# A change to a kernel

A Trainium2 kernel in Tile. Each change is traced through the code before it is run; then its result is given, and at the end why.

## The inputs

From the reference program:

~~~python
D_MODEL = 1024
BATCH = 1
SEQ = 1024
DEPTH = 1
SSM_WIDTH = D_MODEL // 2
SSM_GROUP_CH = 16
SSM_GROUPS = SSM_WIDTH // SSM_GROUP_CH
SSM_STATE = 64
SGU_WIDTH = D_MODEL // 2
SGU_HEADS = 8
SGU_HEAD_DIM = SGU_WIDTH // SGU_HEADS
SGU_CHUNK = 128
IN_WIDTH = SSM_WIDTH + 2 * SGU_WIDTH
N_GROUPS = 4
EXPERTS_PER_GROUP = 8
N_EXPERTS = N_GROUPS * EXPERTS_PER_GROUP
TOP_K = 2
D_FF_EXPERT = D_MODEL // 2
EXPERT_BLOCK = 128
RMS_EPS = 1e-6
LN_EPS = 1e-5
kernel_name = "hybrid_s5_sgu_hmoe_block"
_first_inputs = setup_inputs
_narrow_inputs = setup_inputs
~~~

The reference program's inputs, by name, type and shape:

~~~text
x: float32 [1, 1024, 1024]
c: float32 [1, 1024]
w_ada: float32 [1, 1024, 6144]
b_ada: float32 [1, 6144]
norm1_g: float32 [1, 1024]
w_in: float32 [1, 1024, 1536]
w_gate: float32 [1, 1024, 2048]
b_gate: float32 [1, 2048]
ssm_a_re: float32 [1, 32, 64]
ssm_a_im: float32 [1, 32, 64]
ssm_b_re: float32 [1, 32, 64, 16]
ssm_b_im: float32 [1, 32, 64, 16]
ssm_c_re: float32 [1, 32, 16, 64]
ssm_c_im: float32 [1, 32, 16, 64]
ssm_d: float32 [1, 32, 16]
ssm_log_step: float32 [1, 32]
w_glu: float32 [1, 512, 512]
b_glu: float32 [1, 512]
sgu_ln_g: float32 [1, 512]
sgu_ln_b: float32 [1, 512]
sgu_w: float32 [1, 8, 128, 128]
sgu_b: float32 [1, 8, 128]
w_branch_a: float32 [1, 512, 1024]
w_branch_b: float32 [1, 512, 1024]
w_out: float32 [1, 1024, 1024]
norm2_g: float32 [1, 1024]
w_router_group: float32 [1, 1024, 4]
b_router_group: float32 [1, 4]
w_router_expert: float32 [1, 4, 1024, 8]
b_router_expert: float32 [1, 4, 8]
w1: float32 [1, 32, 1024, 512]
w3: float32 [1, 32, 1024, 512]
w2: float32 [1, 32, 512, 1024]
norm_f_g: float32 [1024]
~~~

## The kernel

This version passes the check below. Parts that the changes do not touch are left out, as marked.

~~~python
import math
from contextlib import ExitStack
import concourse.bass as bass
import concourse.tile as tile
from concourse import mybir
from concourse._compat import with_exitstack
from concourse.masks import make_identity
F32 = mybir.dt.float32
F32R = mybir.dt.float32r
BF16 = mybir.dt.bfloat16
I32 = mybir.dt.int32
U32 = mybir.dt.uint32
AF = mybir.ActivationFunctionType
OP = mybir.AluOpType
AX = mybir.AxisListType
PSUM = bass.MemoryType.PSUM
DRAM = bass.MemoryType.DRAM
P = 128
NT = 1024
DM = 1024
KD = DM // P
NJ = 8
CH = 128
NPAIR = 16
NSTATE = 64
HCH = 16
GB = 8
NBLK = 4
# ... lines 29 to 35 left out
NW2 = 4
NPART = 3
NONE = 4 * NT
TWO_PI = 2.0 * math.pi
ROUND = 12582912.0
@with_exitstack
def hybrid_block(ctx: ExitStack, tc: tile.TileContext, ins, out, dbg=None):
    nc = tc.nc
    V, A, G, T = nc.vector, nc.scalar, nc.gpsimd, nc.tensor
# ... lines 45 to 52 left out
    def k16(nm, shape, dt=F32):
        return pool.tile([P] + shape, dt, name=name(nm), tag="k16", bufs=N16)
    def k4(nm, shape, dt=F32):
        return pool.tile([P] + shape, dt, name=name(nm), tag="k4", bufs=N4)
    def const(nm, shape, dt=F32):
        return pool.tile(shape, dt, name=nm, tag=nm, bufs=1)
    def tmp(nm, shape, dt=F32, bufs=2):
        return pool.tile(shape, dt, name=name(nm), tag=nm, bufs=bufs)
    def ps_mm():
        return psum.tile([P, 512], F32, name=name("mm"), tag="mm", bufs=4)
    def ps_aux():
        return psum.tile([P, 512], F32, name=name("aux"), tag="aux", bufs=4)
    def tt(o, a, b, op, eng=V):
        eng.tensor_tensor(out=o, in0=a, in1=b, op=op)
    def stt(o, a, s, b, op0, op1, **kw):
        V.scalar_tensor_tensor(out=o, in0=a, scalar=s, in1=b, op0=op0, op1=op1, **kw)
    def ts(o, a, s1, s2=None, op0=OP.mult, op1=None, eng=V):
        if op1 is None:
            eng.tensor_scalar(out=o, in0=a, scalar1=s1, scalar2=None, op0=op0)
        else:
            eng.tensor_scalar(out=o, in0=a, scalar1=s1, scalar2=s2, op0=op0, op1=op1)
    def show(nm, ap):
        if dbg and nm in dbg:
            nc.sync.dma_start(out=dbg[nm], in_=ap)
    def act_copy(o, a):
        A.activation(out=o, in_=a, func=AF.Copy)
    def split(raw, hi, lo):
        A.activation(out=hi, in_=raw, func=AF.Copy)
        tt(lo, raw, hi.bitcast(F32), OP.subtract)
    def mm3(ps, lh, ll, rh, rl, first, last):
        T.matmul(out=ps, lhsT=lh, rhs=rh, start=first, stop=False)
        T.matmul(out=ps, lhsT=lh, rhs=rl, start=False, stop=False)
        T.matmul(out=ps, lhsT=ll, rhs=rh, start=False, stop=last)
# ... lines 86 to 89 left out
        V.tensor_scalar(out=yi, in0=a.bitcast(I32), scalar1=1, scalar2=None, op0=OP.arith_shift_right)
        V.tensor_scalar(out=yi, in0=yi, scalar1=-1.0, scalar2=float(0x5F3759DF), op0=OP.mult, op1=OP.add)
# ... lines 92 to 99 left out
    class Weight:
# ... lines 101 to 103 left out
        def load(self):
            if self.raw is None:
                self.raw = k4("wraw", self.shape)
                for view, src in self.sources:
                    nc.sync.dma_start(out=view(self.raw), in_=src)
        def split(self):
            if self.parts is None:
                self.load()
                if self.make:
                    self.parts = self.make()
                else:
                    self.parts = k4("wh", self.shape, F32R), k4("wl", self.shape, F32R)
                split(self.raw, *self.parts)
# ... lines 117 to 120 left out
    def cols(src, k0, nk, n0, n, make=None):
# ... lines 122 to 125 left out
    side = []
    starts = {}
    def pump():
        for g in list(side):
            if next(g, StopIteration) is StopIteration:
                side.remove(g)
    def run_units(n_load, n_split):
        late = None
        for i, (weights, pe, evac, ahead) in enumerate(units):
            for u in units[i:i + n_load + 1]:
                for w in u[0]:
                    w.load()
            if late:
                late()
            for u in units[i:i + n_split + 1]:
                for w in u[0]:
                    w.split()
            if ahead:
                ahead()
            side.extend(starts.pop(i, []))
            pump()
            pe()
            late = evac
        if late:
            late()
# ... lines 151 to 166 stand in the diff
    for nm, src, n in (("c", ins["c"][0], 8), ("g1", ins["norm1_g"][0], 8), ("b1", ins["b_ada"][0, 0:2 * DM], 16),
                       ("bg", ins["b_gate"][0], 16), ("bglu", ins["b_glu"][0], 4), ("lng", ins["sgu_ln_g"][0], 4),
                       ("dsk", ins["ssm_d"][0].rearrange("g h -> (g h)"), 4)):
        nc.scalar.dma_start(out=vrow[at:at + n, :], in_=src.rearrange("(k p) -> k p", p=P))
# ... lines 171 to 185 stand in the diff
        wa[b] = k16("wada", [KD, 2, 256])
        for s in range(2):
            n0 = s * DM + b * 256
# ... lines 189 to 194 stand in the diff
    V.tensor_copy(out=vcol[:, 0:nrow], in_=vps[:, 0:nrow])
    def col(nm, i=0, n=1):
        return vcol[:, rows[nm][0] + i:rows[nm][0] + i + n]
    csig = const("csig", [P, 8])
# ... lines 199 to 279 stand in the diff
        n = 1
        for s in shape:
            n *= s
        def view(t):
            t = t[:, :n]
            if len(shape) == 2:
                return t.rearrange("p (a b) -> p a b", a=shape[0])
            if len(shape) == 3:
                return t.rearrange("p (a b c) -> p a b c", a=shape[0], b=shape[1])
            return t
        u, w = view(u), view(w)
        tt(u, a_im, b_im, OP.mult, eng)
        tt(w, a_re, b_im, OP.mult, eng)
        tt(o_re, a_re, b_re, OP.mult, eng)
        tt(o_im, a_im, b_re, OP.mult, eng)
        tt(o_re, o_re, u, OP.add if conj_b else OP.subtract, eng)
# ... lines 296 to 377 stand in the diff
        tt(u, a_im, b_im, OP.mult, eng)
        tt(w, a_re, b_im, OP.mult, eng)
        tt(o_re, a_re, b_re, OP.mult, eng)
        tt(o_im, a_im, b_re, OP.mult, eng)
        tt(o_re, o_re, u, OP.subtract, eng)
        tt(o_im, o_im, w, OP.add, eng)
    tabs = {}
# ... lines 385 to 390 stand in the diff
              rv_re[:, r4, :, None].to_broadcast(S4), rv_im[:, r4, :, None].to_broadcast(S4),
              fb_re[:, r4, None, :].to_broadcast(S4), fb_im[:, r4, None, :].to_broadcast(S4), V)
        wre = tb[:, 2048:2560].rearrange("p (r i h) -> p r i h", r=4, i=8)
        wni = tb[:, 2560:3072].rearrange("p (r i h) -> p r i h", r=4, i=8)
        cmul4(wre, wni, pw_re[:, r4, 1:9, None].to_broadcast(S4), pw_im[:, r4, 1:9, None].to_broadcast(S4),
              ct_re[:, r4, None, :].to_broadcast(S4), ct_im[:, r4, None, :].to_broadcast(S4), G)
        ts(wni, wni, -1.0, None, eng=G)
        rre = tb[:, 3072:3584].rearrange("p (r a b) -> p r a b", r=4, a=8)
        rim = tb[:, 3584:4096].rearrange("p (r a b) -> p r a b", r=4, a=8)
        cmul4(rre, rim, rh_re[:, r4, :, None].to_broadcast(S4), rh_im[:, r4, :, None].to_broadcast(S4),
              rl_re[:, r4, None, :].to_broadcast(S4), rl_im[:, r4, None, :].to_broadcast(S4), G)
        yield
        ps = [ps_aux(), ps_aux()]
# ... lines 404 to 416 left out
        kpf = tmp("w2", [P, 512], bufs=NW2)[:, 0:240]
        kp = kpf.rearrange("p (q h) -> p q h", h=HCH)
        V.memset(kp[:, 8:15, :], 0.0)
        V.tensor_copy(out=kp[:, 0:8, :], in_=kps[:, 0:P].rearrange("p (j h) -> p j h", j=8))
        stt(kp[:, 7, :], mask16, col("dsk", b), kp[:, 7, :], OP.mult, OP.add)
        yield
        ps = [ps_aux(), ps_aux()]
        for i in range(8):
            T.transpose(ps[i // 4][:, i % 4 * P:(i % 4 + 1) * P], kpf[:, (7 - i) * HCH:(7 - i) * HCH + P], ident)
        yield
        tv = tb[:, 1024:2048].rearrange("p (g i h) -> p g i h", g=GB, i=8)
        for hf in range(2):
            act_copy(tv[:, :, hf * 4:hf * 4 + 4, :], ps[hf].rearrange("p (i g h) -> p g i h", i=4, g=GB))
# ... lines 430 to 443 stand in the diff
        for j in range(4 * h, 4 * h + 4):
            ts(xt[j], xt[j], rs1[:, j:j + 1], None)
        for k in range(KD):
            ps = ps_aux()
            for i in range(4):
                T.transpose(ps[:, i * P:(i + 1) * P], xt[4 * h + i][:, k * P:(k + 1) * P], ident)
            o = xht[k][:, h * 512:(h + 1) * 512]
            if k % 2:
# ... lines 452 to 462 stand in the diff
            za.extend(k4("za", [GB, 8, HCH]) for _ in range(NBLK))
        for b in range(NBLK):
            V.tensor_copy(out=za[b][:, :, j, :], in_=ps[:, b * P:(b + 1) * P].rearrange("p (g h) -> p g h", g=GB))
# ... lines 466 to 506 stand in the diff
    def za_unit(j):
        def pe():
            za_ps[j] = ps_mm()
            for k in range(KD):
                za_mm(za_ps[j], j, k)
        unit([], pe, lambda: za_read(j, za_ps[j]))
    for j in range(NA, NJ):
        za_unit(j)
    yt = {}
    def ssm(b):
        tb = tabs[b]
        ps = [ps_aux(), ps_aux()]
# ... lines 519 to 522 left out
        for hf in range(2):
# ... lines 524 to 526 left out
        for w in range(2):
            for g in range(GB):
                t_, r = g % 2, g // 2
                T.matmul(out=sps[w][64 * t_:64 * t_ + 64, r * P:(r + 1) * P],
                         lhsT=tb[:, w * 512 + g * 64:w * 512 + (g + 1) * 64], rhs=ut[:, g, :],
                         start=True, stop=True, tile_position=(0, 64 * t_))
        yield
        rre, rim = tb[:, 3072:3584], tb[:, 3584:4096]
        gr = k4("gr", [2, 512])
        t1_ = tmp("w2", [P, 512], bufs=NW2)
        t2_ = tmp("w2", [P, 512], bufs=NW2)
        tt(gr[:, 0], sps[0], rre, OP.mult)
        tt(t1_, sps[1], rim, OP.mult)
        tt(gr[:, 1], sps[1], rre, OP.mult)
        tt(t2_, sps[0], rim, OP.mult)
        tt(gr[:, 0], gr[:, 0], t1_, OP.subtract)
        tt(gr[:, 1], gr[:, 1], t2_, OP.add)
# ... lines 544 to 550 stand in the diff
        G.memset(hs[:, :, :, 0:1], 0.0)
        def s4(ap):
            return ap.rearrange("p (r c) -> p r c", r=4)[:, :, 0:P - 1]
        u1 = tmp("w2", [P, 512], bufs=NW2)
        u2 = tmp("w2", [P, 512], bufs=NW2)
        ho_re, ho_im = hs[:, 0, :, 1:P], hs[:, 1, :, 1:P]
        tt(s4(u1), s4(gr[:, 1]), s4(rim), OP.mult, G)
        tt(ho_re, s4(gr[:, 0]), s4(rre), OP.mult, G)
        tt(ho_re, ho_re, s4(u1), OP.add, G)
        tt(s4(u2), s4(gr[:, 0]), s4(rim), OP.mult, G)
        tt(ho_im, s4(gr[:, 1]), s4(rre), OP.mult, G)
        tt(ho_im, ho_im, s4(u2), OP.subtract, G)
        yield
        yield
        ps = [ps_aux(), ps_aux()]
        for t_ in range(2):
            sl = slice(64 * t_, 64 * t_ + 64)
# ... lines 568 to 576 left out
        for t_ in range(2):
# ... lines 578 to 584 left out
        for hf in range(2):
# ... lines 586 to 589 left out
    def gate_units(d, s):
        w = cols(wgate, 0, KD, s * DM + d * P, P)
        box = {}
        def half(hf):
            sl = slice(hf * 512, (hf + 1) * 512)
            def pe():
                box[hf] = ps_mm()
                for k in range(KD):
                    mm3(box[hf], w.hi(k), w.lo(k), xh(k, sl), xl(k, sl), k == 0, k == KD - 1)
            def evac():
                if hf == 0:
                    box["g"] = k4("gate", [NT])
                A.activation(out=box["g"][:, sl], in_=box[hf], func=AF.Sigmoid, bias=col("bg", 8 * s + d))
                if hf == 1:
                    nc.gpsimd.dma_start(out=gdram[s][d], in_=box["g"])
            unit([w], pe, evac)
        half(0)
        half(1)
    first_gate = len(units)
# ... lines 609 to 613 left out
    def sgu_tables():
        wsr = k4("wsr", [8, P])
        nc.sync.dma_start(out=wsr, in_=ins["sgu_w"][0].rearrange("h t s -> t h s"))
        lnb = k4("lnb", [512])
        nc.sync.dma_start(out=lnb, in_=ins["sgu_ln_b"][0].rearrange("(o n) -> o n", o=1).to_broadcast([P, 512]))
        for t_ in range(2):
            nc.sync.dma_start(out=bias2[64 * t_:64 * t_ + 64],
                              in_=ins["sgu_b"][0].rearrange("(a t) s -> t a s", t=2)[t_:t_ + 1].to_broadcast([64, 4, P]))
        yield
        G.affine_select(out=wsr, in_=wsr, pattern=[[0, 8], [-1, P]], compare_op=OP.is_ge, fill=0.0, base=0, channel_multiplier=1)
        yield
        ps = [ps_aux(), ps_aux()]
        for h in range(8):
            T.transpose(ps[h // 4][:, h % 4 * P:(h % 4 + 1) * P], wsr[:, h, :], ident)
        yield
        wst = sg["wst"] = k4("wst", [8, P])
        for hf in range(2):
            act_copy(wst[:, hf * 4:hf * 4 + 4].rearrange("p h t -> p (h t)"), ps[hf])
        yield
        ps = ps_aux()
        for ct in range(4):
            for t_ in range(2):
                h = 2 * ct + t_
                T.matmul(out=ps[64 * t_:64 * t_ + 64, ct * P:(ct + 1) * P], lhsT=lnb[:, h * 64:(h + 1) * 64],
                         rhs=wst[:, h, :], start=True, stop=True, tile_position=(0, 64 * t_))
        yield
        tt(bias2, bias2, ps.rearrange("p (a t) -> p a t", a=4), OP.add)
    def sgu_mix(m, zps):
        sl = slice(m * P, (m + 1) * P)
        if m == 0:
            sg["mixed"] = k16("mixed", [4, NT])
        mixed = sg["mixed"]
        zv = tmp("w2", [P, 512], bufs=NW2)
        A.activation(out=zv, in_=zps, func=AF.Gelu_apprx_tanh)
        st = tmp("bst", [P, 6])
        V.bn_stats(out=st, in_=zv)
        mv = tmp("bmv", [P, 2])
        V.bn_aggr(out=mv, in_=st)
        rs = tmp("rsv", [P, 1])
        ts(mv[:, 1:2], mv[:, 1:2], LN_EPS, None, OP.add)
# ... lines 654 to 659 stand in the diff
                h = 2 * ct + t_
                T.matmul(out=mx[64 * t_:64 * t_ + 64, ct * P:(ct + 1) * P], lhsT=zv[:, h * 64:(h + 1) * 64],
                         rhs=sg["wst"][:, h, :], start=True, stop=True, tile_position=(0, 64 * t_))
        yield
        for ct in range(4):
            stt(mixed[:, ct, sl], mx[:, ct * P:(ct + 1) * P], col("lng", ct), bias2[:, ct], OP.mult, OP.add)
    wv = [cols(w_in, 2 * q, 2, 1024, 512) for q in range(4)]
    def zv_unit(m):
        sl = slice(m * P, (m + 1) * P)
        box = {}
        def pe():
            box[0] = ps_mm()
            for k in range(KD):
# ... lines 673 to 678 left out
    first_zv = len(units)
# ... lines 680 to 682 left out
    def zu_units(ct):
        w = cols(w_in, 0, KD, 512 + ct * P, P)
        def half(hf):
            sl = slice(hf * 512, (hf + 1) * 512)
            box = {}
            def pe():
                box[0] = ps_mm()
                for k in range(KD):
                    mm3(box[0], w.hi(k), w.lo(k), xh(k, sl), xl(k, sl), k == 0, k == KD - 1)
            def evac():
                if hf == 0:
                    ybh.append(k4("ybh", [NT], F32R))
                    ybl.append(k4("ybl", [NT], F32R))
                ug = tmp("w2", [P, 512], bufs=NW2)
                A.activation(out=ug, in_=box[0], func=AF.Gelu_apprx_tanh)
# ... lines 698 to 708 stand in the diff
        for b in range(NBLK):
            ytp[b] = k4("ytl", [NT], F32R)
            split(yt[b], ytp["h"][:, b], ytp[b])
            yield
    wglu = [cols(ins["w_glu"][0], 2 * q, 2, 0, 512) for q in range(2)]
    yap = []
    def glu_unit(ct, hf):
        sl = slice(hf * 512, (hf + 1) * 512)
        cw = slice(ct * P, (ct + 1) * P)
# ... lines 718 to 734 left out
    for ct in range(4):
        for hf in range(2):
# ... lines 737 to 748 left out
    def branch_units(d):
# ... lines 750 to 756 left out
        def pe(s, hf):
            sl = slice(hf * 512, (hf + 1) * 512)
# ... lines 759 to 763 left out
        def evac(s, hf):
            if not mg:
                mg.extend(k16("mg", [KD, 512]) for _ in range(2))
            sl = slice(hf * 512, (hf + 1) * 512)
# ... lines 768 to 796 left out
    def mod_rows(which):
        for i in which:
# ... lines 799 to 820 left out
            pss = [ps_aux(), ps_aux()]
            for q in range(4):
                T.matmul(out=pss[q // 2][:, q % 2 * 256:(q % 2 + 1) * 256], lhsT=ident[:, 32 * q:32 * q + 1].to_broadcast([P, P]),
                         rhs=m[:, 0:256], start=True, stop=True)
            if i == 4:
                n2 = bcast_row(ins["norm2_g"][0], "n2g")
            yield
            for h in range(2):
                act_copy(o[:, h * 512:(h + 1) * 512], pss[h])
            if i == 4:
                stt(o, o, 1.0, n2, OP.add, OP.mult)
    def bcast_row(src, nm):
        t = k4(nm, [DM])
# ... lines 834 to 865 stand in the diff
        t = k4("h", [DM])
        nc.sync.dma_start(out=t, in_=x[j * P:(j + 1) * P, :])
        hres.append(t)
    def small(nm, n=1, dt=F32):
        return tmp("r_" + nm, [P, n], dt)
    def first_max(vals, n, nm):
        m = small(nm + "m")
        V.tensor_reduce(out=m, in_=vals, axis=AX.X, op=OP.max)
        e = small(nm + "e", 8)[:, :n]
        ts(e, vals, m, None, OP.is_equal)
        stt(e, e, -8.0, iota8[:, :n], OP.mult, OP.add)
        ix = small(nm + "i")
        V.tensor_reduce(out=ix, in_=e, axis=AX.X, op=OP.min)
# ... lines 879 to 881 left out
    def route(j):
        sl = slice(j * P, (j + 1) * P)
        h = hres[j]
        xn2 = k4("xn2", [DM])
        sq = tmp("sq", [P, 1])
        A.activation(out=xn2, in_=h, func=AF.Square, accum_out=sq)
# ... lines 888 to 898 left out
        for hf in range(2):
# ... lines 900 to 911 left out
        A.activation(out=ex4, in_=L[:, 0:4], func=AF.Exp, bias=ngm, accum_out=gs)
# ... lines 913 to 915 left out
        V.tensor_reduce(out=s8, in_=pr_.rearrange("p g e -> p e g"), axis=AX.X, op=OP.add)
# ... lines 917 to 920 left out
        ex = small("ex")
        tt(ex, m2, m1, OP.subtract)
        A.activation(out=ex, in_=ex, func=AF.Exp)
# ... lines 924 to 929 left out
        V.reciprocal(out=pg, in_=gs)
        dn = small("dn")
        ts(dn, ex, 1.0, None, OP.add)
        V.reciprocal(out=dn, in_=dn)
        rv = tmp("r_rv", [P, 2, 2], I32)
        V.tensor_copy(out=rv[:, :, 0], in_=rowid[:, j])
# ... lines 936 to 940 left out
        T.matmul(out=pps_[:, 0:NEXP], lhsT=before, rhs=mb, start=True, stop=False)
        T.matmul(out=pps_[:, 0:NEXP], lhsT=ones, rhs=cum, start=False, stop=True)
# ... lines 943 to 989 left out
    wx = {}
    for j in range(2, NJ):
        for n in range(2):
            unit([], lambda j=j, n=n: out_mm(j, n, range(KD)), lambda j=j, n=n: out_read(j, n),
# ... lines 994 to 1006 stand in the diff
    cps_ = ps_aux()
    T.matmul(out=cps_[:, 0:NEXP], lhsT=ones, rhs=cum, start=True, stop=True)
    thr = const("thr", [P, 7])
    ts(thr, iota[:, 0:7], float(P), float(P), OP.mult, OP.add)
    over = const("over", [P, NEXP, 7])
    cnt = const("cnt", [P, NEXP])
    def overflow():
        V.tensor_copy(out=cnt, in_=cps_[:, 0:NEXP])
        tt(over, cnt[:, :, None].to_broadcast([P, NEXP, 7]), thr[:, None, :].to_broadcast([P, NEXP, 7]), OP.is_gt)
        V.tensor_reduce(out=cnt, in_=over, axis=AX.X, op=OP.add)
        ts(nxi[:, 0:NEXP], cnt, 1.0, None, OP.add)
        V.tensor_reduce(out=anyo, in_=cnt, axis=AX.X, op=OP.max)
        ts(nxi[:, NEXP:NEXP + 1], anyo, 1.0, float(NEXP), OP.min, OP.mult)
# ... lines 1020 to 1024 left out
    V.tensor_copy(out=yidx, in_=tb_[:, :, 0])
# ... lines 1026 to 1042 left out
        G.indirect_dma_start(out=xg, out_offset=None, in_=xrows[:, :],
                             in_offset=bass.IndirectOffsetOnAxis(ap=xi, axis=0),
                             bounds_check=NT - 1, oob_is_err=False)
# ... lines 1046 to 1061 left out
        A.activation(out=hid, in_=hp[0], func=AF.Silu)
# ... lines 1063 to 1082 left out
        return G.indirect_dma_start(out=ybuf[:, :], out_offset=bass.IndirectOffsetOnAxis(ap=yi, axis=0),
                                    in_=yo, in_offset=None, bounds_check=2 * NT - 1, oob_is_err=False)
# ... lines 1085 to 1137 left out
    for _ in range(N16):
# ... lines 1139 to 1143 left out
    for hf in range(2):
        x_turn(xg[0], *xt_[0], hf)
    overflow()
    for at, (nm, e, i) in enumerate(stream):
# ... lines 1148 to 1199 left out
    for j in range(NJ):
        sl = slice(j * P, (j + 1) * P)
# ... lines 1202 to 1204 left out
        sq = tmp("sq", [P, 1])
        oo = k4("oo", [DM])
        A.activation(out=oo, in_=h, func=AF.Square, accum_out=sq)
# ... lines 1208 to 1217 left out
def kernel(**inputs):
# ... lines 1219 to 1225 left out
    for nm in _INS:
        a = _np.ascontiguousarray(inputs[nm])
        arrays[f"in_{nm}"] = a
        args[nm] = nc.dram_tensor(f"in_{nm}", a.shape, _mybir.dt.from_np(a.dtype), kind="ExternalInput").ap()
# ... lines 1230 to 1234 left out
~~~

## The check

Each version is built for the chip and then run in the instruction-level simulator with its race detector on. The run must end, and the outputs must be finite and agree with the reference within bounds. A version can fail by a data race, a semaphore race, a deadlock, NaN or inf, wrong values, a read of memory that it has not written, or a refusal by the build. The simulator fills memory that was never written with NaN and refuses most reads of bytes that still belong to an earlier tile. Tile gives a tile its slot at its first write; tiles of one tag take their slots in the order in which the code first writes them, while other ready work may be reordered; a deadlock over slots is found when the kernel is built.

## Change 1, to the kernel above

~~~diff
--- before.py
+++ after.py
@@ -151,16 +151,8 @@
     ctx.enter_context(tc.manual_schedule())
     ident = const("ident", [P, P])
     make_identity(nc, ident)
-    xt = []
-    for j in range(NJ):
-        t = k4("x", [DM])
-        nc.sync.dma_start(out=t, in_=x[j * P:(j + 1) * P, :])
-        xt.append(t)
-    prow = k4("prow", [3, P])[0:16]
-    nc.scalar.dma_start(out=prow[:, 0, :], in_=ins["ssm_a_re"][0].rearrange("(r t) n -> r (t n)", t=2))
-    nc.scalar.dma_start(out=prow[:, 1, :], in_=ins["ssm_a_im"][0].rearrange("(r t) n -> r (t n)", t=2))
-    lstep = const("lstep", [16, 2])
-    nc.scalar.dma_start(out=lstep, in_=ins["ssm_log_step"][0].rearrange("(r t) -> r t", t=2))
+    mask16 = const("mask16", [P, HCH])
+    V.tensor_reduce(out=mask16, in_=ident.rearrange("p (g h) -> p h g", h=HCH), axis=AX.X, op=OP.add)
     vrow = k4("vrow", [P])[0:64]
     rows = {}
     at = 0
@@ -171,15 +163,11 @@
         rows[nm] = (at, n)
         at += n
     nrow = at
-    pq = k4("pq", [4, NPAIR, HCH])
-    br, bi, ct_re, ct_im = (pq[:, i] for i in range(4))
-    for t_, src in ((br, ins["ssm_b_re"][0]), (bi, ins["ssm_b_im"][0])):
-        for s in range(2):
-            nc.gpsimd.dma_start(out=t_[s * 64:(s + 1) * 64], in_=src.rearrange("(r t) n h -> t n r h", t=2)[s])
-    cc = k4("cc", [2, NBLK, 2, NSTATE])
-    for w, src in enumerate((ins["ssm_c_re"][0], ins["ssm_c_im"][0])):
-        for s in range(2):
-            nc.gpsimd.dma_start(out=cc[:, w, :, s, :], in_=src.rearrange("(b g) h n -> (g h) b n", b=NBLK))
+    prow = k4("prow", [3, P])[0:16]
+    lstep = const("lstep", [16, 2])
+    nc.scalar.dma_start(out=lstep, in_=ins["ssm_log_step"][0].rearrange("(r t) -> r t", t=2))
+    nc.scalar.dma_start(out=prow[:, 0, :], in_=ins["ssm_a_re"][0].rearrange("(r t) n -> r (t n)", t=2))
+    nc.scalar.dma_start(out=prow[:, 1, :], in_=ins["ssm_a_im"][0].rearrange("(r t) n -> r (t n)", t=2))
     wada = ins["w_ada"][0]
     wa = {}
     def load_mod(b):
@@ -189,6 +177,21 @@
             nc.sync.dma_start(out=wa[b][:, :, s, :], in_=wada[:, n0:n0 + 256].rearrange("(k p) n -> p k n", p=P))
     w_in = ins["w_in"][0]
     wz = [cols(w_in, 2 * q, 2, 0, 512) for q in range(4)]
+    xt = [k4("x", [DM]) for _ in range(NJ)]
+    def load_x(h):
+        for j in range(4 * h, 4 * h + 4):
+            nc.sync.dma_start(out=xt[j], in_=x[j * P:(j + 1) * P, :])
+    load_x(0)
+    load_mod(0)
+    load_x(1)
+    load_mod(1)
+    wz[0].load()
+    load_mod(2)
+    wz[1].load()
+    load_mod(3)
+    pq = k4("pq", [4, NPAIR, HCH])
+    br, bi, ct_re, ct_im = (pq[:, i] for i in range(4))
+    cc = k4("cc", [2, NBLK, 2, NSTATE])
     vps = ps_aux()
     T.transpose(vps[:, 0:nrow], vrow[0:nrow, :], ident[0:nrow, 0:nrow])
     vcol = const("vcol", [P, 64])
@@ -199,81 +202,7 @@
     A.activation(out=csig, in_=col("c", 0, 8), func=AF.Sigmoid)
     cact = const("cact", [P, 8])
     tt(cact, csig, col("c", 0, 8), OP.mult)
-    spt = k4("sp", [64, 16])
-    spn = [0]
-    def sm(nm):
-        spn[0] += 1
-        return spt[:, spn[0] - 1]
-    def vexp(o, a, n, p):
-        k, r, q, e, m = (sm("ex")[:p, :n] for _ in range(5))
-        e = e.bitcast(I32)
-        ts(m, a, -87.3, None, OP.is_ge)
-        ts(r, a, -87.3, 89.0, OP.max, OP.min)
-        ts(k, r, 1.4426950408889634, ROUND, OP.mult, OP.add)
-        ts(k, k, -ROUND, None, OP.add)
-        stt(r, k, -0.693359375, r, OP.mult, OP.add)
-        stt(r, k, 2.12194440e-4, r, OP.mult, OP.add)
-        ts(q, r, 1.0 / 5040, None)
-        for c in (1.0 / 720, 1.0 / 120, 1.0 / 24, 1.0 / 6, 0.5, 1.0):
-            stt(q, q, c, r, OP.add, OP.mult)
-        ts(q, q, 1.0, None, OP.add)
-        ts(e, k, 127.0, 8388608.0, OP.add, OP.mult)
-        tt(q, q, m, OP.mult)
-        tt(o, q, e.bitcast(F32), OP.mult)
-    dt2 = const("dt2", [16, 2])
-    vexp(dt2, lstep, 2, 16)
-    V.tensor_copy(out=prow[:, 2, :].rearrange("r (t n) -> r t n", t=2),
-                  in_=dt2[:, :, None].to_broadcast([16, 2, NSTATE]))
-    pps = ps_aux()
-    for i in range(3):
-        T.transpose(pps[:, i * 16:(i + 1) * 16], prow[:, i, :], ident[0:16, 0:16])
-    par = const("par", [P, 3, 16])
-    V.tensor_copy(out=par.rearrange("p a r -> p (a r)"), in_=pps[:, 0:48])
-    lam_re = sm("lr")
-    ts(lam_re, par[:, 0, :], -1e-4, None, OP.min)
-    lam_im = par[:, 1, :]
-    dtq = par[:, 2, :]
-    xr = sm("xr")
-    tt(xr, lam_re, dtq, OP.mult)
-    mag = sm("mag")
-    vexp(mag, xr, 16, P)
-    th = sm("th")
-    tt(th, lam_im, dtq, OP.mult)
-    kk = sm("kk")
-    ts(kk, th, 1.0 / TWO_PI, ROUND, OP.mult, OP.add)
-    ts(kk, kk, -ROUND, None, OP.add)
-    c1 = 6.28125
-    c2 = 0.00193500518798828125
-    c3 = TWO_PI - c1 - c2
-    for cst in (c1, c2, c3):
-        stt(th, kk, -cst, th, OP.mult, OP.add)
-    ts(th, th, 0.25, None)
-    z = sm("z")
-    tt(z, th, th, OP.mult)
-    sn = sm("sn")
-    cs = sm("cs")
-    ts(sn, z, 1.0 / 362880, None)
-    for c in (-1.0 / 5040, 1.0 / 120, -1.0 / 6):
-        stt(sn, sn, c, z, OP.add, OP.mult)
-    stt(sn, sn, 1.0, th, OP.add, OP.mult)
-    ts(cs, z, -1.0 / 3628800, None)
-    for c in (1.0 / 40320, -1.0 / 720, 1.0 / 24, -0.5):
-        stt(cs, cs, c, z, OP.add, OP.mult)
-    ts(cs, cs, 1.0, None, OP.add)
-    t0 = sm("t0")
-    t1 = sm("t1")
-    for _ in range(2):
-        tt(t0, sn, sn, OP.mult)
-        stt(sn, sn, 2.0, cs, OP.mult, OP.mult)
-        ts(cs, t0, -2.0, 1.0, OP.mult, OP.add)
-    pp = k4("pp", [50, NPAIR])
-    def pslice(o, n):
-        return pp[:, o:o + n].rearrange("p n r -> p (n r)").rearrange("p (r n) -> p r n", n=n)
-    pw_re, pw_im, rv_re, rv_im, rh_re, rh_im = (pslice(o, n) for o, n in ((0, 9), (9, 9), (18, 8), (26, 8), (34, 8), (42, 8)))
-    V.memset(pw_re[:, :, 0], 1.0)
-    V.memset(pw_im[:, :, 0], 0.0)
-    tt(pw_re[:, :, 1], mag, cs, OP.mult)
-    tt(pw_im[:, :, 1], mag, sn, OP.mult)
+    S = {}
     def cmul(o_re, o_im, a_re, a_im, b_re, b_im, shape, eng=V, conj_b=False, nm="cm"):
         u = tmp("w2", [P, 512], bufs=NW2)
         w = tmp("w2", [P, 512], bufs=NW2)
@@ -296,82 +225,176 @@
         tt(o_im, o_im, w, OP.subtract if conj_b else OP.add, eng)
     def bc(ap, n):
         return ap.to_broadcast([P, NPAIR, n])
-    for lo_, n in ((1, 1), (2, 2), (4, 4)):
-        cmul(pw_re[:, :, lo_ + 1:lo_ + 1 + n], pw_im[:, :, lo_ + 1:lo_ + 1 + n],
-             pw_re[:, :, 1:1 + n], pw_im[:, :, 1:1 + n],
-             bc(pw_re[:, :, lo_:lo_ + 1], n), bc(pw_im[:, :, lo_:lo_ + 1], n), [NPAIR, n])
-    for j in range(8):
-        V.tensor_copy(out=rv_re[:, :, j], in_=pw_re[:, :, 7 - j])
-        V.tensor_copy(out=rv_im[:, :, j], in_=pw_im[:, :, 7 - j])
-    den = sm("den")
-    tt(den, lam_re, lam_re, OP.mult)
-    tt(t0, lam_im, lam_im, OP.mult)
-    tt(den, den, t0, OP.add)
-    V.reciprocal(out=den, in_=den)
-    nr = sm("nr")
-    ts(nr, pw_re[:, :, 1], -1.0, None, OP.add)
-    f_re = sm("f_re")
-    f_im = sm("f_im")
-    ai1 = pw_im[:, :, 1]
-    tt(f_re, nr, lam_re, OP.mult)
-    tt(t0, ai1, lam_im, OP.mult)
-    tt(f_re, f_re, t0, OP.add)
-    tt(f_re, f_re, den, OP.mult)
-    tt(f_im, ai1, lam_re, OP.mult)
-    tt(t0, nr, lam_im, OP.mult)
-    tt(f_im, f_im, t0, OP.subtract)
-    tt(f_im, f_im, den, OP.mult)
-    pr = k4("pr", [4, NPAIR, HCH])
-    fb_re, fb_im, rl_re, rl_im = (pr[:, i] for i in range(4))
-    cmul(fb_re, fb_im, br, bi, bc(f_re[:, :, None], HCH), bc(f_im[:, :, None], HCH), [NPAIR, HCH])
-    mag8 = sm("mag8")
-    tt(mag8, mag, mag, OP.mult)
-    tt(mag8, mag8, mag8, OP.mult)
-    tt(mag8, mag8, mag8, OP.mult)
-    ph = k4("ph", [2, NPAIR, 10])
-    ph_re, ph_im = ph[:, 0], ph[:, 1]
-    def unit_phase(re, im):
-        tt(t0, re, re, OP.mult)
-        tt(t1, im, im, OP.mult)
-        tt(t0, t0, t1, OP.add)
-        ts(t0, t0, -0.5, 1.5, OP.mult, OP.add)
-        tt(re, re, t0, OP.mult)
-        tt(im, im, t0, OP.mult)
-    V.tensor_copy(out=ph_re[:, :, 0], in_=cs)
-    ts(ph_im[:, :, 0], sn, -1.0, None)
-    unit_phase(ph_re[:, :, 0], ph_im[:, :, 0])
-    for l in range(9):
-        a_re, a_im = ph_re[:, :, l], ph_im[:, :, l]
-        o_re, o_im = ph_re[:, :, l + 1], ph_im[:, :, l + 1]
-        tt(t0, a_im, a_im, OP.mult)
-        tt(o_re, a_re, a_re, OP.mult)
-        tt(o_re, o_re, t0, OP.subtract)
-        stt(o_im, a_re, 2.0, a_im, OP.mult, OP.mult)
-        unit_phase(o_re, o_im)
-    for re, im, base, lv in ((rl_re, rl_im, 3, 4), (rh_re, rh_im, 7, 3)):
-        V.memset(re[:, :, 0], 1.0)
-        V.memset(im[:, :, 0], 0.0)
-        for l in range(lv):
-            n = 1 << l
-            cmul(re[:, :, n:2 * n], im[:, :, n:2 * n], re[:, :, 0:n], im[:, :, 0:n],
-                 bc(ph_re[:, :, base + l:base + l + 1], n), bc(ph_im[:, :, base + l:base + l + 1], n), [NPAIR, n])
-    cb = k4("cb", [2, NPAIR, 2, HCH])
-    cb_re, cb_in = cb[:, 0], cb[:, 1]
-    G.memset(cb_re, 0.0)
-    G.memset(cb_in, 0.0)
-    for w, ct in enumerate((ct_re, ct_im)):
-        cps = ps_aux()
-        for b in range(NBLK):
-            T.transpose(cps[:, b * P:(b + 1) * P], cc[:, w, b].rearrange("p s n -> p (s n)"), ident)
-        cv = cps.rearrange("p (r t h) -> p r t h", t=2, h=HCH)
+    def ssm_params():
+        spt = k4("sp", [64, 16])
+        spn = [0]
+        def sm(nm):
+            spn[0] += 1
+            return spt[:, spn[0] - 1]
+        def vexp(o, a, n, p):
+            k, r, q, e, m = (sm("ex")[:p, :n] for _ in range(5))
+            e = e.bitcast(I32)
+            ts(m, a, -87.3, None, OP.is_ge)
+            ts(r, a, -87.3, 89.0, OP.max, OP.min)
+            ts(k, r, 1.4426950408889634, ROUND, OP.mult, OP.add)
+            ts(k, k, -ROUND, None, OP.add)
+            stt(r, k, -0.693359375, r, OP.mult, OP.add)
+            stt(r, k, 2.12194440e-4, r, OP.mult, OP.add)
+            ts(q, r, 1.0 / 5040, None)
+            for c in (1.0 / 720, 1.0 / 120, 1.0 / 24, 1.0 / 6, 0.5, 1.0):
+                stt(q, q, c, r, OP.add, OP.mult)
+            ts(q, q, 1.0, None, OP.add)
+            ts(e, k, 127.0, 8388608.0, OP.add, OP.mult)
+            tt(q, q, m, OP.mult)
+            tt(o, q, e.bitcast(F32), OP.mult)
+        yield
+        dt2 = const("dt2", [16, 2])
+        vexp(dt2, lstep, 2, 16)
+        yield
+        V.tensor_copy(out=prow[:, 2, :].rearrange("r (t n) -> r t n", t=2),
+                      in_=dt2[:, :, None].to_broadcast([16, 2, NSTATE]))
+        pps = ps_aux()
+        for i in range(3):
+            T.transpose(pps[:, i * 16:(i + 1) * 16], prow[:, i, :], ident[0:16, 0:16])
+        par = const("par", [P, 3, 16])
+        V.tensor_copy(out=par.rearrange("p a r -> p (a r)"), in_=pps[:, 0:48])
+        yield
+        lam_re = sm("lr")
+        ts(lam_re, par[:, 0, :], -1e-4, None, OP.min)
+        lam_im = par[:, 1, :]
+        dtq = par[:, 2, :]
+        xr = sm("xr")
+        tt(xr, lam_re, dtq, OP.mult)
+        mag = sm("mag")
+        vexp(mag, xr, 16, P)
+        yield
+        th = sm("th")
+        tt(th, lam_im, dtq, OP.mult)
+        kk = sm("kk")
+        ts(kk, th, 1.0 / TWO_PI, ROUND, OP.mult, OP.add)
+        ts(kk, kk, -ROUND, None, OP.add)
+        c1 = 6.28125
+        c2 = 0.00193500518798828125
+        c3 = TWO_PI - c1 - c2
+        for cst in (c1, c2, c3):
+            stt(th, kk, -cst, th, OP.mult, OP.add)
+        ts(th, th, 0.25, None)
+        yield
+        z = sm("z")
+        tt(z, th, th, OP.mult)
+        sn = sm("sn")
+        cs = sm("cs")
+        ts(sn, z, 1.0 / 362880, None)
+        for c in (-1.0 / 5040, 1.0 / 120, -1.0 / 6):
+            stt(sn, sn, c, z, OP.add, OP.mult)
+        stt(sn, sn, 1.0, th, OP.add, OP.mult)
+        ts(cs, z, -1.0 / 3628800, None)
+        for c in (1.0 / 40320, -1.0 / 720, 1.0 / 24, -0.5):
+            stt(cs, cs, c, z, OP.add, OP.mult)
+        ts(cs, cs, 1.0, None, OP.add)
+        yield
+        t0 = sm("t0")
+        t1 = sm("t1")
+        for _ in range(2):
+            tt(t0, sn, sn, OP.mult)
+            stt(sn, sn, 2.0, cs, OP.mult, OP.mult)
+            ts(cs, t0, -2.0, 1.0, OP.mult, OP.add)
+        yield
+        pp = k4("pp", [50, NPAIR])
+        def pslice(o, n):
+            return pp[:, o:o + n].rearrange("p n r -> p (n r)").rearrange("p (r n) -> p r n", n=n)
+        pw_re, pw_im, rv_re, rv_im, rh_re, rh_im = (pslice(o, n) for o, n in ((0, 9), (9, 9), (18, 8), (26, 8), (34, 8), (42, 8)))
+        V.memset(pw_re[:, :, 0], 1.0)
+        V.memset(pw_im[:, :, 0], 0.0)
+        tt(pw_re[:, :, 1], mag, cs, OP.mult)
+        tt(pw_im[:, :, 1], mag, sn, OP.mult)
+        for lo_, n in ((1, 1), (2, 2), (4, 4)):
+            cmul(pw_re[:, :, lo_ + 1:lo_ + 1 + n], pw_im[:, :, lo_ + 1:lo_ + 1 + n],
+                 pw_re[:, :, 1:1 + n], pw_im[:, :, 1:1 + n],
+                 bc(pw_re[:, :, lo_:lo_ + 1], n), bc(pw_im[:, :, lo_:lo_ + 1], n), [NPAIR, n])
+            if n != 2:
+                yield
+        for j in range(8):
+            V.tensor_copy(out=rv_re[:, :, j], in_=pw_re[:, :, 7 - j])
+            V.tensor_copy(out=rv_im[:, :, j], in_=pw_im[:, :, 7 - j])
+            if j == 7:
+                yield
+        den = sm("den")
+        tt(den, lam_re, lam_re, OP.mult)
+        tt(t0, lam_im, lam_im, OP.mult)
+        tt(den, den, t0, OP.add)
+        V.reciprocal(out=den, in_=den)
+        nr = sm("nr")
+        ts(nr, pw_re[:, :, 1], -1.0, None, OP.add)
+        f_re = sm("f_re")
+        f_im = sm("f_im")
+        ai1 = pw_im[:, :, 1]
+        tt(f_re, nr, lam_re, OP.mult)
+        tt(t0, ai1, lam_im, OP.mult)
+        tt(f_re, f_re, t0, OP.add)
+        tt(f_re, f_re, den, OP.mult)
+        tt(f_im, ai1, lam_re, OP.mult)
+        tt(t0, nr, lam_im, OP.mult)
+        tt(f_im, f_im, t0, OP.subtract)
+        tt(f_im, f_im, den, OP.mult)
+        yield
+        pr = k4("pr", [4, NPAIR, HCH])
+        fb_re, fb_im, rl_re, rl_im = (pr[:, i] for i in range(4))
+        cmul(fb_re, fb_im, br, bi, bc(f_re[:, :, None], HCH), bc(f_im[:, :, None], HCH), [NPAIR, HCH])
+        yield
+        mag8 = sm("mag8")
+        tt(mag8, mag, mag, OP.mult)
+        tt(mag8, mag8, mag8, OP.mult)
+        tt(mag8, mag8, mag8, OP.mult)
+        ph = k4("ph", [2, NPAIR, 10])
+        ph_re, ph_im = ph[:, 0], ph[:, 1]
+        def unit_phase(re, im):
+            tt(t0, re, re, OP.mult)
+            tt(t1, im, im, OP.mult)
+            tt(t0, t0, t1, OP.add)
+            ts(t0, t0, -0.5, 1.5, OP.mult, OP.add)
+            tt(re, re, t0, OP.mult)
+            tt(im, im, t0, OP.mult)
+        V.tensor_copy(out=ph_re[:, :, 0], in_=cs)
+        ts(ph_im[:, :, 0], sn, -1.0, None)
+        unit_phase(ph_re[:, :, 0], ph_im[:, :, 0])
+        for l in range(9):
+            a_re, a_im = ph_re[:, :, l], ph_im[:, :, l]
+            o_re, o_im = ph_re[:, :, l + 1], ph_im[:, :, l + 1]
+            tt(t0, a_im, a_im, OP.mult)
+            tt(o_re, a_re, a_re, OP.mult)
+            tt(o_re, o_re, t0, OP.subtract)
+            stt(o_im, a_re, 2.0, a_im, OP.mult, OP.mult)
+            if l in (1, 3, 5, 7, 8):
+                unit_phase(o_re, o_im)
+                yield
+        for re, im, base, lv in ((rl_re, rl_im, 3, 4), (rh_re, rh_im, 7, 3)):
+            V.memset(re[:, :, 0], 1.0)
+            V.memset(im[:, :, 0], 0.0)
+            for l in range(lv):
+                n = 1 << l
+                cmul(re[:, :, n:2 * n], im[:, :, n:2 * n], re[:, :, 0:n], im[:, :, 0:n],
+                     bc(ph_re[:, :, base + l:base + l + 1], n), bc(ph_im[:, :, base + l:base + l + 1], n), [NPAIR, n])
+                if l % 2:
+                    yield
+        cb = k4("cb", [2, NPAIR, 2, HCH])
+        cb_re, cb_in = cb[:, 0], cb[:, 1]
+        G.memset(cb_re, 0.0)
+        G.memset(cb_in, 0.0)
+        for w, ct in enumerate((ct_re, ct_im)):
+            cps = ps_aux()
+            for b in range(NBLK):
+                T.transpose(cps[:, b * P:(b + 1) * P], cc[:, w, b].rearrange("p s n -> p (s n)"), ident)
+            cv = cps.rearrange("p (r t h) -> p r t h", t=2, h=HCH)
+            for s in range(2):
+                V.tensor_copy(out=ct[s * 64:(s + 1) * 64], in_=cv[s * 64:(s + 1) * 64, :, s, :])
+            yield
         for s in range(2):
-            V.tensor_copy(out=ct[s * 64:(s + 1) * 64], in_=cv[s * 64:(s + 1) * 64, :, s, :])
-    for s in range(2):
-        sl = slice(s * 64, (s + 1) * 64)
-        V.tensor_copy(out=cb_re[sl, :, s, :], in_=ct_re[sl])
-        ts(cb_in[sl, :, s, :], ct_im[sl], -1.0, None)
-    mask16 = const("mask16", [P, HCH])
-    V.tensor_reduce(out=mask16, in_=ident.rearrange("p (g h) -> p h g", h=HCH), axis=AX.X, op=OP.add)
+            sl = slice(s * 64, (s + 1) * 64)
+            V.tensor_copy(out=cb_re[sl, :, s, :], in_=ct_re[sl])
+            ts(cb_in[sl, :, s, :], ct_im[sl], -1.0, None)
+        S.update(pw=(pw_re, pw_im), rv=(rv_re, rv_im), rh=(rh_re, rh_im), fb=(fb_re, fb_im), rl=(rl_re, rl_im),
+                 ct=(ct_re, ct_im), cb=(cb_re, cb_in), mag8=mag8)
     def cmul4(o_re, o_im, a_re, a_im, b_re, b_im, eng):
         u = tmp("w2", [P, 512], bufs=NW2).rearrange("p (r a b) -> p r a b", r=4, a=8)
         w = tmp("w2", [P, 512], bufs=NW2).rearrange("p (r a b) -> p r a b", r=4, a=8)
@@ -385,6 +408,8 @@
     def build_tables(b):
         tb = tabs[b] = k16("tab", [4096])
         r4 = slice(4 * b, 4 * b + 4)
+        (pw_re, pw_im), (rv_re, rv_im), (rh_re, rh_im), (rl_re, rl_im), (fb_re, fb_im), (ct_re, ct_im), (cb_re, cb_in) = (
+            S[nm] for nm in ("pw", "rv", "rh", "rl", "fb", "ct", "cb"))
         sb = k4("sbr", [2, 512])
         S4 = [P, 4, 8, HCH]
         cmul4(sb[:, 0].rearrange("p (r j h) -> p r j h", r=4, j=8), sb[:, 1].rearrange("p (r j h) -> p r j h", r=4, j=8),
@@ -430,14 +455,11 @@
     ssq = const("ssq1", [P, 8])
     rs1 = const("rs1", [P, 8])
     xht = [k4("xht", [NT]) for _ in range(KD)]
-    for h in range(2):
+    def norm_half(h):
         sl = slice(4 * h, 4 * h + 4)
         for j in range(4 * h, 4 * h + 4):
-            sq2 = tmp("w2", [P, 512], bufs=NW2)
-            A.activation(out=sq2, in_=xt[j][:, 0:512], func=AF.Square, accum_out=ssq[:, j:j + 1])
-            part = tmp("sqp", [P, 1])
-            A.activation(out=sq2, in_=xt[j][:, 512:DM], func=AF.Square, accum_out=part)
-            tt(ssq[:, j:j + 1], ssq[:, j:j + 1], part, OP.add)
+            sq = k4("sqs", [DM])
+            A.activation(out=sq, in_=xt[j], func=AF.Square, accum_out=ssq[:, j:j + 1])
         ms = tmp("ms", [P, 4])
         ts(ms, ssq[:, sl], 1.0 / DM, RMS_EPS, OP.mult, OP.add)
         rsqrt(rs1[:, sl], ms, 4)
@@ -452,11 +474,37 @@
                 V.tensor_copy(out=o, in_=ps)
             else:
                 act_copy(o, ps)
+    mcs = {}
+    def mod_block(b):
+        mps = ps_aux()
+        for k in range(KD):
+            for q in range(4):
+                T.matmul(out=mps[32 * q:32 * q + 32, 0:P], lhsT=cact[:, k:k + 1].to_broadcast([P, 32]),
+                         rhs=wa[b][:, k, q // 2, (q % 2) * P:(q % 2 + 1) * P],
+                         start=(k == 0), stop=(k == KD - 1), tile_position=(0, 32 * q))
+        mrow = tmp("mrow", [P, P])
+        act_copy(mrow, mps[:, 0:P])
+        tps = ps_aux()
+        T.transpose(tps[:, 0:P], mrow, ident)
+        mc = mcs[b] = tmp("mc", [P, 4], bufs=4)
+        mcv = mc.rearrange("p (s i) -> p s i", s=2)
+        tt(mcv, tps[:, 0:P].rearrange("p (s i z) -> p s i z", s=2, i=2)[:, :, :, 0],
+           col("b1", 0, 16).rearrange("p (s k) -> p s k", s=2)[:, :, 2 * b:2 * b + 2], OP.add)
+        stt(mc[:, 2:4], mc[:, 2:4], 1.0, col("g1", 2 * b, 2), OP.add, OP.mult)
     xn = {}
     def xh(k, sl):
         return xn[0, k // 4][:, k % 4, sl]
     def xl(k, sl):
         return xn[1, k // 4][:, k % 4, sl]
+    def xn_block(b):
+        mc = mcs[b]
+        if b % 2 == 0:
+            for lv in range(2):
+                xn[lv, b // 2] = k16(f"xn{lv}{b // 2}", [4, NT], F32R)
+        for i in range(2):
+            k = 2 * b + i
+            ts(xht[k], xht[k], mc[:, 2 + i:3 + i], mc[:, i:i + 1], OP.mult, OP.add)
+            split(xht[k], xh(k, slice(None)), xl(k, slice(None)))
     za = []
     def za_read(j, ps):
         if not za:
@@ -466,41 +514,45 @@
     def za_mm(ps, j, k):
         cs_ = slice(j, NT, 8)
         mm3(ps, xh(k, cs_), xl(k, cs_), wz[k // 2].hi(k % 2), wz[k // 2].lo(k % 2), k == 0, k == KD - 1)
+    def ssm_setup():
+        for i, _ in enumerate(ssm_params()):
+            if i % 3 == 2:
+                yield
+        first = build_tables(0)
+        for _ in range(3):
+            yield next(first)
+        second = build_tables(1)
+        for g in (first, second):
+            for _ in g:
+                yield
     NA = 4
-    load_mod(0)
-    wz[0].load()
-    load_mod(1)
-    wz[1].load()
+    norm_half(0)
+    mod_block(0)
+    norm_half(1)
+    wz[0].split()
+    xn_block(0)
+    mod_block(1)
     acc = [ps_mm() for _ in range(NA)]
     for b in range(4):
-        mps = ps_aux()
-        for k in range(KD):
-            for q in range(4):
-                T.matmul(out=mps[32 * q:32 * q + 32, 0:P], lhsT=cact[:, k:k + 1].to_broadcast([P, 32]),
-                         rhs=wa[b][:, k, q // 2, (q % 2) * P:(q % 2 + 1) * P],
-                         start=(k == 0), stop=(k == KD - 1), tile_position=(0, 32 * q))
         if b < 2:
-            load_mod(b + 2)
             wz[b + 2].load()
-        mrow = tmp("mrow", [P, P])
-        act_copy(mrow, mps[:, 0:P])
-        tps = ps_aux()
-        T.transpose(tps[:, 0:P], mrow, ident)
-        mc = tmp("mc", [P, 4])
-        mcv = mc.rearrange("p (s i) -> p s i", s=2)
-        tt(mcv, tps[:, 0:P].rearrange("p (s i z) -> p s i z", s=2, i=2)[:, :, :, 0],
-           col("b1", 0, 16).rearrange("p (s k) -> p s k", s=2)[:, :, 2 * b:2 * b + 2], OP.add)
-        stt(mc[:, 2:4], mc[:, 2:4], 1.0, col("g1", 2 * b, 2), OP.add, OP.mult)
-        wz[b].split()
-        if b % 2 == 0:
-            for lv in range(2):
-                xn[lv, b // 2] = k16(f"xn{lv}{b // 2}", [4, NT], F32R)
-        for i in range(2):
-            k = 2 * b + i
-            ts(xht[k], xht[k], mc[:, 2 + i:3 + i], mc[:, i:i + 1], OP.mult, OP.add)
-            split(xht[k], xh(k, slice(None)), xl(k, slice(None)))
-            for j in range(NA):
-                za_mm(acc[j], j, k)
+        if b == 1:
+            for t_, src in ((br, ins["ssm_b_re"][0]), (bi, ins["ssm_b_im"][0])):
+                for s in range(2):
+                    nc.sync.dma_start(out=t_[s * 64:(s + 1) * 64], in_=src.rearrange("(r t) n h -> t n r h", t=2)[s])
+            for w, src in enumerate((ins["ssm_c_re"][0], ins["ssm_c_im"][0])):
+                for s in range(2):
+                    nc.sync.dma_start(out=cc[:, w, :, s, :], in_=src.rearrange("(b g) h n -> (g h) b n", b=NBLK))
+            side.append(ssm_setup())
+        if b < 3:
+            wz[b + 1].split()
+            xn_block(b + 1)
+        for j in range(NA):
+            for i in range(2):
+                za_mm(acc[j], j, 2 * b + i)
+        if b < 2:
+            mod_block(b + 2)
+        pump()
     for j in range(NA):
         za_read(j, acc[j])
     za_ps = {}
@@ -544,7 +596,7 @@
         for w in range(2):
             for r in range(4):
                 V.tensor_tensor_scan(out=gr[:, w, r * P:(r + 1) * P],
-                                     data0=mag8[:, 4 * b + r:4 * b + r + 1].to_broadcast([P, P]),
+                                     data0=S["mag8"][:, 4 * b + r:4 * b + r + 1].to_broadcast([P, P]),
                                      data1=gr[:, w, r * P:(r + 1) * P], initial=0.0, op0=OP.mult, op1=OP.add)
         yield
         hs = k4("hs", [2, 4, P])
@@ -654,6 +706,7 @@
         rsqrt(rs, mv[:, 1:2], 1)
         ts(zv, zv, mv[:, 0:1], rs, OP.subtract, OP.mult)
         yield
+        yield
         mx = ps_aux()
         for ct in range(4):
             for t_ in range(2):
@@ -698,11 +751,11 @@
                 tt(ug, ug, sg["mixed"][:, ct, sl], OP.mult)
                 split(ug, ybh[ct][:, sl], ybl[ct][:, sl])
             unit([w], pe, evac)
-        half(0)
-        half(1)
+        return half
     first_zu = len(units)
-    for ct in range(4):
-        zu_units(ct)
+    zu = [zu_units(ct) for ct in range(4)]
+    for ct, hf in ((0, 0), (1, 0), (0, 1), (1, 1), (2, 0), (2, 1), (3, 0), (3, 1)):
+        zu[ct](hf)
     ytp = {}
     def yt_split():
         ytp["h"] = k16("yth", [4, NT], F32R)
@@ -834,32 +887,34 @@
         nc.sync.dma_start(out=t, in_=src.rearrange("(o n) -> o n", o=1).to_broadcast([P, DM]))
         return t
     wr = const("wr", [P, KD, 36])
-    nc.gpsimd.dma_start(out=wr[:, :, 0:4], in_=ins["w_router_group"][0].rearrange("(k p) g -> p k g", p=P))
-    for g in range(4):
-        nc.gpsimd.dma_start(out=wr[:, :, 4 + 8 * g:12 + 8 * g],
-                            in_=ins["w_router_expert"][0, g].rearrange("(k p) e -> p k e", p=P))
     rb = const("rb", [P, 36])
-    nc.gpsimd.dma_start(out=rb[:, 0:4], in_=ins["b_router_group"][0].rearrange("(o n) -> o n", o=1).to_broadcast([P, 4]))
-    nc.gpsimd.dma_start(out=rb[:, 4:36], in_=ins["b_router_expert"][0].rearrange("g e -> (g e)").rearrange("(o n) -> o n", o=1).to_broadcast([P, 32]))
     iota = const("iota", [P, 8])
-    G.iota(iota, pattern=[[1, 8]], base=0, channel_multiplier=0, allow_small_or_imprecise_dtypes=True)
     iota8 = const("iota8", [P, 8])
-    ts(iota8, iota, 8.0, None, OP.add)
     ones = const("ones", [P, P], BF16)
-    V.memset(ones, 1.0)
     before = const("before", [P, P], BF16)
-    G.affine_select(out=before, in_=ones, pattern=[[1, P]], compare_op=OP.is_gt, fill=0.0, base=0, channel_multiplier=-1)
     rowid = const("rowid", [P, NJ, 2], I32)
-    G.iota(rowid, pattern=[[P, NJ], [NT, 2]], base=0, channel_multiplier=1)
     cum = const("cum", [P, NEXP], BF16)
-    V.memset(cum, 0.0)
     table = dram.tile([NT * NEXP, 2], I32, name="table")
     ybuf = dram.tile([2 * NT, DM], F32, name="ybuf")
     xrows = dram.tile([NT, DM], F32, name="xrows")
-    empty = k4("empty", [512], I32)
-    G.memset(empty, 0)
-    G.memset(empty.rearrange("p (a w) -> p a w", w=2)[:, :, 0], NONE)
-    nc.gpsimd.dma_start(out=table.rearrange("(p a) w -> p (a w)", p=P), in_=empty)
+    def router_constants():
+        nc.sync.dma_start(out=wr[:, :, 0:4], in_=ins["w_router_group"][0].rearrange("(k p) g -> p k g", p=P))
+        for g in range(4):
+            nc.sync.dma_start(out=wr[:, :, 4 + 8 * g:12 + 8 * g],
+                                in_=ins["w_router_expert"][0, g].rearrange("(k p) e -> p k e", p=P))
+        nc.sync.dma_start(out=rb[:, 0:4], in_=ins["b_router_group"][0].rearrange("(o n) -> o n", o=1).to_broadcast([P, 4]))
+        nc.sync.dma_start(out=rb[:, 4:36], in_=ins["b_router_expert"][0].rearrange("g e -> (g e)").rearrange("(o n) -> o n", o=1).to_broadcast([P, 32]))
+        G.iota(iota, pattern=[[1, 8]], base=0, channel_multiplier=0, allow_small_or_imprecise_dtypes=True)
+        ts(iota8, iota, 8.0, None, OP.add)
+        V.memset(ones, 1.0)
+        G.affine_select(out=before, in_=ones, pattern=[[1, P]], compare_op=OP.is_gt, fill=0.0, base=0, channel_multiplier=-1)
+        G.iota(rowid, pattern=[[P, NJ], [NT, 2]], base=0, channel_multiplier=1)
+        V.memset(cum, 0.0)
+        empty = k4("empty", [512], I32)
+        G.memset(empty, 0)
+        G.memset(empty.rearrange("p (a w) -> p a w", w=2)[:, :, 0], NONE)
+        nc.gpsimd.dma_start(out=table.rearrange("(p a) w -> p (a w)", p=P), in_=empty)
+        yield
     hres = []
     scatters = []
     def h_load(j):
@@ -994,13 +1049,10 @@
                  out_prep(j + 1) if n == 0 else None)
     starts[first_glu] = [mod_rows([2, 3, 4])]
     starts[first_out + 1] = [mod_rows([5])]
-    side.extend((build_tables(0), build_tables(1)))
-    for b, at_ in ((0, 2), (1, 8), (2, 20), (3, 32)):
-        starts[first_gate + at_] = [ssm(b)]
-    starts[first_gate + 14] = [build_tables(2)]
-    starts[first_gate + 20].append(build_tables(3))
-    starts[first_gate + 26] = [sgu_tables()]
-    starts[first_zu + 5] = [yt_split()]
+    for at_, g in ((first_gate + 8, ssm(0)), (first_gate + 14, ssm(1)), (first_gate + 19, build_tables(2)),
+                   (first_gate + 25, build_tables(3)), (first_gate + 25, ssm(2)), (first_gate + 31, ssm(3)),
+                   (first_zv + 4, router_constants()), (first_gate + 24, sgu_tables()), (first_zu + 3, yt_split())):
+        starts.setdefault(at_, []).append(g)
     run_units(2, 1)
     while side:
         pump()
~~~

### Trace

1. Hunks in order.
 - Setup: `mask16` moves up. The `prow`, `lstep` and x loads move, and `load_mod(0..3)` and `wz[0..1].load()` are issued early. `pq` and `cc` are declared but not yet filled (tags k4, k16).
 - `ssm_params` becomes a generator, publishes through `S`, and calls `unit_phase` on only some levels.
 - `build_tables` unpacks `S`.
 - `norm_half` squares into k4 `sqs`. `mod_block` and `xn_block` are split out, with `mc` at bufs=4.
 - `ssm_setup` drives the parameters and tables 0 and 1. The `pq`/`cc` DMAs run at b == 1, on sync.
 - ssm reads `S["mag8"]`.
 - `sgu_mix` gains a yield, and the zu units are reordered.
 - `router_constants` becomes a generator.
 - Start indices are changed.

2. Do the b loop's names exist in time? Before it: `mod_block(0)`, both norm halves, `wz[0].split()`, `xn_block(0)`, `mod_block(1)`.
 - b=0 loads wz[2], splits wz[1] (loaded early), and runs `xn_block(1)` with `mcs[1]`, present. Matmuls use k=0,1 with wz[0]; then `mod_block(2)`.
 - b=1 loads wz[3], splits wz[2], and runs `xn_block(2)` with `mcs[2]`. Matmuls use k=2,3; then `mod_block(3)`.
 - b=2 splits wz[3] and runs `xn_block(3)`. b=3 only multiplies k=6,7.
 - `start` is set at k==0 and `stop` at k==7, once per `acc[j]`, and each acc is a whole [P,512] fp32 tile, one bank. The order within a bank is unchanged. Four mc tiles fit bufs=4. This closes.

3. k16 slots: is there room for four wada tiles at once? N16 is not printed. The old code held four xn tiles and, pumping tables 0 and 1 together, two tabs, so N16 is at least 6. First writes now run wada0..3, xn00, xn10 (six), then xn01 and xn11 in `xn_block(2)` at b=1. The readers of wada0 and wada1, `mod_block(0)` and `mod_block(1)`, are already emitted. tab0 and tab1 take the slots of wada2 and wada3, read at the ends of b=0 and b=1. This closes.

4. Are pq and cc written before they are read? The DMAs sit above `side.append(ssm_setup())` at b==1, and the first pump follows. br and bi are read at the `cmul(fb_re...)` step, cc in the transposes, both later. ct_re and ct_im are filled by the copies from `cps`, as before. `lstep` and `prow[:, 0:2]` are loaded in setup; `prow[:, 2]` is written before its transpose. Closed by that order.

5. Do tables 0 and 1 finish before their ssm? Yields of `ssm_params`: 7 through the t0 loop, 2 from the power cmuls, 1 at j==7, 1 after f_im, 1 after fb, 5 from the phase levels, 2 from rl, 1 from rh, 2 from the cc loop, 22 in all. `i % 3 == 2` gives yields at i=2,5,...,20, seven. Pump 8 ends the parameters, fills `S` and starts table 0.
 - Pumps 1-3 fall at b=1..3, 4-7 in the four za units, and 8 at the first gate unit if no other unit lies between. ssm(0) starts at pump 16, ssm(1) at 22.
 - With about six steps per table, table 0 ends near pump 13 and table 1 near 18. `yield next(first)` three times is safe, because build_tables prints three yields.
 - Exact counts depend on omitted lines, but there is slack, and `ssm_setup` is earlier in `side` than either ssm.

6. Do the `S` names match? The unpack pairs pw, rv, rh, rl, fb, ct, cb with the same key order. `S.update` comes at the generator's end, before `next(first)` runs a body. In `ssm_params`, br, bi, ct_re and ct_im are closure names never assigned there. sp columns: 10 from two vexp calls plus about 15, below 64. This closes.

7. Numerics: `unit_phase` now runs at l = 1,3,5,7,8. Squaring doubles the relative magnitude error, so two squarings leave a few fp32 ulps before the Newton step `1.5 - 0.5*|p|^2` removes them. No material error accumulates.

8. The extra yield in `sgu_mix`: does zu read `mixed` before it is written? m=7 is the unit before first_zu, and its evac runs as `late` in unit first_zu. In the old code zu (0, hf=1) was unit first_zu+1, with evac at first_zu+2 before that pump. The old code passed, so the write of mixed for m=7 was emitted by pump first_zu+1. One more yield moves it to pump first_zu+2. The new order places (0,1) third, so its evac is at first_zu+3, before that pump but after pump first_zu+2. The hf=0 halves need m ≤ 3 only. `ybh.append` runs for (0,0), then (1,0), then (2,0), so `ybh[ct]` indices match. This closes exactly.

9. w2 with four slots: zv now lives one pump longer. At steady state two zv tiles are live when ssm(3) takes t1_, t2_ or u1, u2: four. The ssm pairs die within their step. kpf of table 3 should be gone by first_zv, since it starts at gate+25. It fits without a spare.

10. Late starts. tab2 at gate+19 needs tab0's last read: ssm(0) starts at +8, eleven pumps earlier (twelve before). tab3 at +25 likewise follows ssm(1) at +14. ssm(2) follows table 2 by six pumps, the old gap; ssm(3) follows table 3 by six as well. `mixed` needs tab2's slot near gate+35, ten pumps after ssm(2). `yth` at zu+3 needs tab3's, about twelve after ssm(3). The printed ssm yields suggest about eight to ten steps; the remaining lines are left out.

11. aux, four slots: near gate+26, sgu_tables, table 3 and ssm(2) may want six banks. Does that form a cycle? The older pairs' readers are evacuating copies or products that need no later aux tile, so a first write can wait for them. No cycle appears in the printed lines. Same-bank engine conflicts are ordered by Tile's dependencies.

12. k4: sgu_tables now overlaps the live pq, pp, pr and cb, adding about three tiles; two zu weights stay alive together. N4 is not printed, so the total cannot be formed. At norm time the count drops, since the parameter tiles are not yet written.

13. Router constants: is anything read early? `router_constants` runs at first_zv+4, before the glu, out and route work. `thr` reading iota and `cps_` reading ones stand after `run_units` in the printed order. `before` reads ones after the memset. The table fill by DMA precedes any scatter in code, and table is a tracked Tile DRAM tile. The moved loads are plain copies on sync, which the Trainium skill's DMA page lists as the issuer for simple loads. This closes.

14. New operand legality: Square over [P,1024] of SBUF fp32 into a k4 tile with an accumulator matches the form in `route`. The `mask16` reduce runs after `make_identity`. GpSimd gets no PSUM operand in the changed lines. yt_split at zu+3 uses its four steps by zu+6, ahead of first_glu.

15. No fault was found. The riskiest new access is zu (0,1) reading `mixed` columns 896-1023 after the added yield, closed by the reordered tuple `(0, 0), (1, 0), (0, 1)`. The remaining risk is a slot cycle in k4 or aux that the unprinted lines would decide. The forecast is a pass.

Verdict before the run: it passes the check (chance of passing: 80 in 100).

### Result

The version passed the check.

## Why change 1 passed

A near version read memory that it had not written, or went out of bounds:

~~~text
RuntimeError: Attempt to read data for sbuf tensor mixed_352_2664 (id: 260) accessed memory that's potentially conflicting with
  - tab_248_1934 (line 54, id: 195)
~~~

From that version to this one:

~~~diff
--- before.py
+++ after.py
@@ -752,9 +752,9 @@
                 split(ug, ybh[ct][:, sl], ybl[ct][:, sl])
             unit([w], pe, evac)
-        half(0)
-        half(1)
+        return half
     first_zu = len(units)
-    for ct in range(4):
-        zu_units(ct)
+    zu = [zu_units(ct) for ct in range(4)]
+    for ct, hf in ((0, 0), (1, 0), (0, 1), (1, 1), (2, 0), (2, 1), (3, 0), (3, 1)):
+        zu[ct](hf)
     ytp = {}
     def yt_split():
~~~

The tightest place is the last chunk of `mixed`. Column slices are written one `m` at a time by the `stt` after the last `yield` in `sgu_mix`, and the change puts one more `yield` before it. Counting from the earlier version's pass, the write for `m == 7` (columns 896 to 1023) moves from the pump of unit `first_zu + 1` to that of `first_zu + 2`.

`run_units` calls `late()` before `pump()`. With `half(0)` and `half(1)` in sequence, zu (0, 1) is unit `first_zu + 1`, so its evac reads `sg["mixed"][:, ct, sl]` in unit `first_zu + 2`, ahead of the write. The order `(0, 0), (1, 0), (0, 1)` puts that evac in unit `first_zu + 3`, after it. The (1, 0) half that takes the freed place needs only columns 0 to 511, so `m` up to 3.

The near version lacks only this reorder, and its message says a read of `mixed_352_2664` met bytes of `tab_248_1934`. The message supplies the rule: a tile's bytes that it has not yet written may still be an earlier tile's. The two share tag `k16`. The message names no instruction; the reader is likely the evac of zu (0, 1).

On a chip. No chip run of this version is shown, and a pass in the simulator leaves that open.

The trace in hindsight. The forecast was right. Step 8 decided it: it found the late write of `m == 7` and the reorder that answers it, which is what the near run shows. Step 1 slips on a tag: it sets `(tags k4, k16)` beside `pq` and `cc`, which the code allocates with `k4` alike. The recounts hold: 22 yields in `ssm_params` and seven in its driver, 25 `sp` columns, and a gap of eleven pumps against twelve for the table slots. Step 8 took the old write time from the earlier pass, since the evac in `zv_unit` is left out; the near failure agrees with it. Steps 3, 5, 10, 11 and 12 rested partly on left-out lines or on the unprinted `N16` and `N4`. The pass settles the k4, k16 and aux slot doubts for the build and the simulator.

To carry over. When a `yield` is added to a pumped generator that fills a tile slice by slice, recount the unit whose pump emits the last slice against the first evac that reads it, remembering that `late()` runs before `pump()`.
